# A change to a kernel

A Trainium2 kernel in Tile. Each change is traced through the code before it is run; then its result is given, and at the end why.

## The inputs

From the reference program:

~~~python
D_MODEL = 1024
BATCH = 1
SEQ = 512
DEPTH = 2
CHUNK = 64
N_MIXERS = 2
HEAD_SIZE = 64
N_HEADS = D_MODEL // HEAD_SIZE
D_FF = 4 * D_MODEL
CONV_WIDTH = 3
D_DECAY_LORA = 64
D_AAA_LORA = 64
D_MV_LORA = 32
D_GATE_LORA = 160
N_CONV_LAYERS = (DEPTH + 1) // 2
N_RWKV_LAYERS = DEPTH // 2
N_VRES = max(N_RWKV_LAYERS - 1, 0)
N_MOD = 6
NORM_EPS = 1e-6
GN_EPS = 64e-5
N_A_LAYERS = DEPTH // 2
N_B_LAYERS = DEPTH - N_A_LAYERS
GDN_HEADS = 8
GDN_DK = 128
GDN_DV = 128
GDN_KDIM = GDN_HEADS * GDN_DK
GDN_VDIM = GDN_HEADS * GDN_DV
QKV_DIM = 2 * GDN_KDIM + GDN_VDIM
GDN_PROJ_DIM = QKV_DIM + GDN_VDIM + 2 * GDN_HEADS
CONV_WIDTH_2 = 4
SB_HEADS = 8
SB_DH = D_MODEL // SB_HEADS
SB_DIM = SB_HEADS * SB_DH
Q_BLOCK = 128
D_FF_2 = -(-8 * D_MODEL // (3 * 256)) * 256
EPS = 1e-6
_drawn_inputs = setup_inputs
def setup_inputs(seed=0):
    out = dict(first_inputs(seed))
    for name, value in second_inputs(seed + 1).items():
        if name != "x":
            out[name + "_2"] = value
    return out
def setup_inputs(seed=0):
    import zlib
    import numpy as np
    out = dict(_drawn_inputs(seed))
    spreads = {}
    factors = {'rw_w1': 8.0,
     'rw_w2': 8.0,
     'rw_a0': 7.363,
     'rw_a1': 7.137,
     'rw_a2': 7.176,
     'rw_k_k': 2.97,
     'rw_ln_w': 7.011,
     'rw_ln_b': 8.0,
     'attn_norm_2': 5.245,
     'ffn_norm_2': 5.213,
     'gdn_o_gain_2': 8.0,
     'kv_norm_2': 24.507,
     'k_gain_2': 24.186,
     'sb_q_gain_2': 23.656}
    for name, (base, spread) in spreads.items():
        noise = np.random.default_rng([zlib.crc32(name.encode()), seed]).standard_normal(out[name].shape)
        drawn = base * np.exp(spread * noise) if base else spread * noise
        out[name] = __import__('jax').numpy.asarray(drawn.astype(out[name].dtype))
    for name, factor in factors.items():
        out[name] = (out[name] * factor).astype(out[name].dtype)
    return out
~~~

## The kernel

This version passes the check below. Parts that the changes do not touch are left out, as marked.

~~~python
from contextlib import ExitStack
import numpy as np
import concourse.bass as bass
import concourse.tile as tile
from concourse import mybir
from concourse._compat import with_exitstack
F32 = mybir.dt.float32
F32R = mybir.dt.float32r
AF = mybir.ActivationFunctionType
ALU = mybir.AluOpType
P = 128
S = 512
D = 1024
KD = 8
# ... lines 15 to 17 left out
def _vec_names():
# ... lines 19 to 28 left out
    names += ["w0", "a0", "k_k", "k_a", "r_k", "ln_w", "ln_b"]
    names += ["attn_norm0", "attn_norm1", "ffn_norm0", "ffn_norm1", "kv_norm"]
    names += [f"gconv{j}{t}" for j in range(4) for t in "qkv"]
    names.append("cc")
    return names
VEC = {n: i * KD for i, n in enumerate(_vec_names())}
NVEC = len(VEC) * KD
VEC_OG = NVEC
VEC_KG = NVEC + 1
VEC_QG = NVEC + 2
NVEC += 3
CST = {}
_c = 0
# ... lines 42 to 48 stand in the diff
NCST = _c
def _consts():
    c = np.zeros((P, NCST), np.float32)
    i = np.arange(P)
    def put(n, a):
        o, w = CST[n]
        c[:, o:o + w] = a
    blk = (i[:, None] // 64) == (i[None, :] // 64)
    put("ident", np.eye(P))
    put("bd1", blk)
    put("hsel", blk[:, ::64])
    put("bdc", np.eye(P) - blk / 64.0)
    put("bdm", blk / 64.0)
    put("strict_bd", blk & (i[:, None] < i[None, :]))
    put("incl_st", (i[:, None] % 64) <= i[None, :64])
    put("addm", np.where(i[None, :] >= i[:, None], 0.0, NEG))
# ... lines 65 to 74 stand in the diff
    kt = k // P
    return np.ascontiguousarray(w.reshape(kt, P, m // bc, bc).transpose(2, 1, 0, 3)).reshape(m // bc, P, kt * bc)
def _cols(*ws, width=P):
    n = ws[0].shape[1] // width
    return np.concatenate([w[:, j * width:(j + 1) * width] for j in range(n) for w in ws], axis=1)
def _feat(v):
    return np.asarray(v).reshape(KD, P).T
def layout(I):
    I = {k: np.asarray(v) for k, v in I.items()}
    A = {}
    A["x"] = np.ascontiguousarray(I["x"][0].T.reshape(KD, P, S).transpose(1, 0, 2))
    vec = np.zeros((P, NVEC), np.float32)
    def put(n, v):
        vec[:, VEC[n]:VEC[n] + KD] = _feat(v)
# ... lines 89 to 126 left out
        sl = slice(m * P, (m + 1) * P)
# ... lines 128 to 154 left out
NRAW = 4
NSPL = 2
PSB = {"mm": 2, "pA": 2, "pB": 2, "pC": 1, "pO": 1}
class Ctx:
    pass
class Kern:
    def __init__(self, ctx, tc, A, out):
        self.ctx, self.tc, self.nc, self.A, self.out = ctx, tc, tc.nc, A, out
        self.const = ctx.enter_context(tc.tile_pool(name="const", bufs=1))
        self.wp = ctx.enter_context(tc.tile_pool(name="wp", bufs=3))
        self.pp = ctx.enter_context(tc.tile_pool(name="pp", bufs=1, space=bass.MemoryType.PSUM))
# ... lines 166 to 179 left out
    def C(self, n):
        if n in self.fill:
            return self.fill[n][:, :]
        o, w = CST[n]
        return self.cst[:, o:o + w]
    def V(self, n, k=None):
        o = VEC[n]
        return self.vec[:, o:o + KD] if k is None else self.vec[:, o + k:o + k + 1]
    def phase(self, name):
        st = ExitStack()
        self.tmp = st.enter_context(self.tc.tile_pool(name="t" + name, bufs=2))
        return st
    def t(self, pool, tag, shape=(P, S), dt=F32, bufs=None):
        if tag in ("c0", "c1", "c2"):
            bufs = 1
        return pool.tile(list(shape), dt, tag=tag, name=tag, bufs=bufs)
    def ps(self, tag):
        return self.pp.tile([P, S], F32, tag=tag, name=tag, bufs=PSB[tag])
    def psa(self, tag="pA"):
        return self.ps("pA")
    def psm(self):
        return self.ps("mm")
    def wstream(self, src, kt=KD):
        nc = self.nc
        for ap in src:
            raw = self.t(self.wp, "raw", (P, KD, P), F32, NRAW)
            rv = raw[:, :kt, :]
            nc.sync.dma_start(rv, ap.rearrange("p (k c) -> p k c", k=kt))
            yield self.wsplit(rv, kt)
    def wsplit(self, rv, kt=KD, n=P):
        hi = self.t(self.wp, "whi", (P, KD, P), F32R, NSPL)[:, :kt, :n]
        lo = self.t(self.wp, "wlo", (P, KD, P), F32R, NSPL)[:, :kt, :n]
        self.split(rv, hi, lo)
        return hi, lo
    def mm(self, w, ahi, alo, ps=None, kt=KD, start=True, stop=True, msz=P):
        nc = self.nc
        hi, lo = w
# ... lines 217 to 227 left out
        ps = [self.psm(), self.psm()]
# ... lines 229 to 234 left out
    def tiles(self, ws, n, ahi, alo):
        for p in self.mm2(ws, ahi, alo):
            yield p
        for _ in range(n - 2):
            yield self.mm(next(ws), ahi, alo)
    def pmul(self, out, a, b, op=ALU.mult):
        self.nc.gpsimd.tensor_tensor(out, a, b, op)
# ... lines 242 to 245 left out
        hi = [self.t(pool, f"{tag}h{k}", (P, S), F32R, bufs) for k in range(n)]
        lo = [self.t(pool, f"{tag}l{k}", (P, S), F32R, bufs) for k in range(n)]
# ... lines 248 to 258 left out
        for kk in range(2):
# ... lines 260 to 268 left out
        ps = self.psa("adaps")
# ... lines 270 to 274 left out
        for _ in range(n):
# ... lines 276 to 286 left out
    def rstd(self, ps, eps, out=None, scale=-0.5, tag="t1"):
        nc = self.nc
        l = self.t(self.tmp, tag)
        nc.scalar.activation(l, ps, AF.Ln, bias=self.C(eps))
        r = out if out is not None else self.t(self.tmp, "t2" if tag == "t1" else "c2")
        nc.scalar.activation(r, l, AF.Exp, scale=scale)
        return r
# ... lines 294 to 296 left out
        nc.scalar.activation(t, r, AF.Square, scale=float(np.sqrt(0.5)))
        nc.vector.scalar_tensor_tensor(t, ps, eps, t, ALU.add, ALU.mult)
        nc.vector.scalar_tensor_tensor(r, t, 1.5, r, ALU.subtract, ALU.mult, reverse0=True)
        return r
    def norm_rstd(self, out=None):
        ps = self.psa("normps")
# ... lines 303 to 307 left out
        sh, sc = self.mod[i][3 * j], self.mod[i][3 * j + 1]
        G = self.t(self.tmp, "G", (P, KD))
        nc.vector.scalar_tensor_tensor(G, sc, 1.0, self.V(f"norm_g{i}{j}"), ALU.add, ALU.mult)
        hi, lo = (None, None) if keep is not None else self.acts(pool, tag)
# ... lines 312 to 321 left out
        hi, lo = self.acts(pool, tag)
# ... lines 323 to 326 left out
    def add_x(self, ps, m, gate=None, last=None):
# ... lines 328 to 335 left out
        nc, A = self.nc, self.A
# ... lines 337 to 370 left out
        ws = self.tiles(self.wstream([self.A[name][b] for b in range(8)]), 8, yh, yl)
# ... lines 372 to 374 left out
    def out_proj2(self, name, pool, tag, Y, gate=None):
        src = self.A[name]
# ... lines 377 to 383 left out
        raw = self.t(self.wp, "raw", (P, KD, P), F32, NRAW)
        self.nc.sync.dma_start(raw, src[:, :, n * P:].rearrange("b p c -> p b c"))
        hi, lo = self.wsplit(raw)
# ... lines 387 to 390 left out
    def mlp(self, i):
        nc, A = self.nc, self.A
        with self.phase("mlp"), self.tc.tile_pool(name="mlp", bufs=1) as pool:
# ... lines 394 to 407 left out
            def down(q, g):
                ws = self.wstream([A["mw2"][(i * 4 + q) * 8 + b] for b in range(8)])
                for m in range(KD):
                    ps = self.mm(next(ws), *g)
# ... lines 412 to 414 left out
            prev = up(0)
            for q in range(1, 4):
                cur = up(q)
                down(q - 1, prev)
                prev = cur
            down(3, prev)
    def table(self, after=None, name="natural_log_exp_and_others"):
        if after is None:
            self.nc.scalar.preload_act_table_set(name)
# ... lines 424 to 499 stand in the diff
                self.rwkv_proj(pool, scr, mr, nrm)
            yk = outer.enter_context(tc.tile_pool(name="ry", bufs=1))
            Y = [self.t(yk, f"y{k}") for k in range(KD)]
            with self.phase("rb"), tc.tile_pool(name="rb", bufs=1) as pool:
                self.table(self.last_act)
                omk = self.t(pool, "omk", (P, KD))
                nc.vector.tensor_scalar(omk, self.V("k_a"), -1.0, 1.0, ALU.mult, ALU.add)
                one65 = self.t(pool, "one65", (P, 8, 65))
# ... lines 508 to 522 stand in the diff
    def rwkv_proj(self, pool, scr, mr, nrm):
        nc, A = self.nc, self.A
        tt, stt, ts = nc.vector.tensor_tensor, nc.vector.scalar_tensor_tensor, nc.vector.tensor_scalar
        act = nc.scalar.activation
        def T(tag, shape=(P, S), bufs=1):
            return self.t(pool, tag, shape, F32, bufs)
        rr = self.norm_rstd()
        sh, scl = self.mod[1][0], self.mod[1][1]
        G = self.t(self.tmp, "G", (P, KD))
        stt(G, scl, 1.0, self.V("norm_g10"), ALU.add, ALU.mult)
        h = [T(f"hh{k}", (P, S + 1)) for k in range(KD)]
        xx = [T(f"xx{k}") for k in range(KD)]
        mv = self.acts(pool, "mv")
        def mixk(j, k, hi, lo):
# ... lines 537 to 549 left out
        def lora(j, c0, ns, ps, start=True, stop=True):
            w = []
            for n in ns:
                raw = self.t(self.wp, "raw", (P, KD, P), F32, NRAW)[:, :, :n]
# ... lines 554 to 556 left out
            for k in range(KD):
                hi, lo = (self.t(pool, "lx" + x, (P, S), F32R, 3) for x in "hl")
# ... lines 559 to 607 left out
        ws = self.tiles(self.wstream(wk), 8, *mr)
        for m in range(2):
            kout(m, next(ws))
        pw = self.ps("pB")
        lora(1, 0, (P,), (pw,), stop=False)
        kout(2, next(ws))
        lora(4, P, (P,), (pw,), start=False)
        kout(3, next(ws))
        Tw, Ta = small(AF.Tanh, pw[0:64, :]), small(AF.Copy, pw[64:P, :])
        pg, pg2 = self.ps("pB"), self.ps("pC")
# ... lines 618 to 630 left out
        for m in range(5, 8):
            lora2(2 * m - 10)
            lora2(2 * m - 9)
            kout(m, next(ws))
        lora2(6)
        lora2(7)
        with ExitStack() as es:
            for i in sig:
                es.enter_context(self.tc.issue_after(i.ins))
            self.last_act = act(nrm[:, :, :], nrm[:, :, :], AF.Sqrt)
        nc.vector.reciprocal(nrm[:, :, :], nrm[:, :, :])
        ws = self.tiles(self.wstream(wv), 8, *mv)
        mix(0, mr)
        for m in range(KD):
            t = self.t(self.tmp, "t2")
# ... lines 646 to 795 stand in the diff
                                                                   space=bass.MemoryType.DRAM) as dp:
            rb = self.t(pool, "rfin")
            self.norm_rstd(rb)
            fa = self.t(pool, "fa", (P, KD))
            nc.vector.tensor_tensor(fa, self.V("final_g"), self.V("attn_norm0"), ALU.mult)
            ah, al = self.gained(pool, lambda k: fa[:, k:k + 1], "a")
            for k in range(KD):
                nc.vector.scalar_tensor_tensor(self.x[k], self.x[k], self.V("final_g", k), rb, ALU.mult, ALU.mult)
                self.sumsq(k, k == 0)
            r12 = self.t(pool, "r12")
            self.norm_rstd(r12)
            nc.vector.tensor_tensor(r12, r12, rb, ALU.mult)
# ... lines 808 to 815 left out
            pt = self.psa("gt")
            for c in range(4):
                nc.tensor.matmul(pt[:, c * 16:(c + 1) * 16], ab[:, c * P:(c + 1) * P], self.C("ident")[:16, :16],
                                 start=True, stop=True)
            nat = self.t(pool, "gnat", (P, 4, 16))
            nc.scalar.copy(nat, pt[:, :64].rearrange("p (c h) -> p c h", c=4))
            beta = self.t(pool, "beta", (P, 4, 8))
            self.sigmoid(beta, nat[:, :, 0:8])
            hd = self.t(pool, "hd", (P, 16))
# ... lines 825 to 831 left out
            pt = self.psa("gt")
# ... lines 833 to 835 left out
            ngc = self.t(pool, "ngc", (P, 4, 8))
            gc = pt[:, 0:32].rearrange("p (c h) -> p c h", c=4)
            nc.scalar.activation(ngc, gc, AF.Copy, scale=-1.0)
            kdc = self.t(pool, "kdc", (P, 4, 8))
            nc.vector.tensor_tensor(kdc, pt[:, 32:64].rearrange("p (c h) -> p c h", c=4), ngc, ALU.add)
            nc.scalar.activation(kdc, kdc, AF.Exp)
            pr = self.psa("gr")
            for c in range(4):
                nc.tensor.matmul(pr[0:8, c * P:(c + 1) * P], g[:, c, :], self.C("tri_incl"), start=True, stop=True)
            gcr = self.t(pool, "gcr", (8, S))
            nc.scalar.copy(gcr, pr[0:8, :])
            ber = self.t(pool, "ber", (8, S))
            self.sigmoid(ber, ab[0:8, :])
            rows = dp.tile([2, 8, S], F32, name="rows")
            nc.sync.dma_start(rows[0], gcr)
# ... lines 851 to 863 stand in the diff
        e = self.t(pool, tag, shape)
        nc.scalar.activation(e, z, AF.Abs)
        nc.scalar.activation(e, e, AF.Exp, scale=-1.0)
        nc.scalar.activation(e, e, AF.Ln, bias=self.C("one"))
        nc.vector.scalar_tensor_tensor(out, z, 0.0, e, ALU.max, ALU.add)
        return e
    def sigmoid(self, e, c, eng=None):
        nc = self.nc
        n = e.shape[0]
        (eng or nc.gpsimd).tensor_scalar(e, c, -40.0, None, ALU.max)
        nc.scalar.activation(e, e, AF.Exp, scale=-1.0)
        nc.scalar.activation(e, e, AF.Ln, bias=self.C("one")[:n])
        nc.scalar.activation(e, e, AF.Exp, scale=-1.0)
    def silu(self, pool, c):
# ... lines 878 to 884 stand in the diff
            return self.t(pool, tag, shape, F32, bufs)
        def v3(a):
            return a.rearrange("p (c t) -> p c t", c=4)
        gcb, beb = T("gcb"), T("beb")
        nc.sync.dma_start(gcb, rows[0, hd:hd + 1, :].to_broadcast([P, S]))
        nc.sync.dma_start(beb, rows[1, hd:hd + 1, :].to_broadcast([P, S]))
        egb = T("egb", bufs=2)
        nc.scalar.activation(egb, gcb, AF.Exp)
        tt(v3(gcb), v3(gcb), self.C("addm")[:, None, :].to_broadcast([P, 4, P]), ALU.add)
        Dm = T("Dm")
        for c in range(4):
            nc.scalar.activation(Dm[:, c * P:(c + 1) * P], gcb[:, c * P:(c + 1) * P], AF.Exp,
                                 bias=ngc[:, c, hd:hd + 1])
        s = {}
        for t in "qkv":
# ... lines 900 to 908 left out
            if t != "v":
                sq = self.t(self.tmp, "t0")
                nc.scalar.activation(sq, c, AF.Square)
                pn = self.psa("pn")
                nc.tensor.matmul(pn, self.C("ones1"), sq, start=True, stop=True)
                rr = self.rstd(pn, "eps6")
                stt(c, c, 128.0 ** -0.5 if t == "q" else 1.0, rr, ALU.mult, ALU.mult)
        ps = self.mm(next(ws), ah, al)
# ... lines 917 to 921 left out
        tt(kb, k, beb, ALU.mult)
        LT, At = T("LT"), T("At", bufs=2)
        pk, pq = self.psa("pk"), self.psa("pq")
        for c in range(4):
            sl = slice(c * P, (c + 1) * P)
            nc.tensor.matmul(pk[:, sl], k[:, sl], kb[:, sl], start=True, stop=True)
            nc.tensor.matmul(pq[:, sl], k[:, sl], q[:, sl], start=True, stop=True)
        tt(At, pq, Dm, ALU.mult)
        tt(v3(Dm), v3(Dm), self.C("strict")[:, None, :].to_broadcast([P, 4, P]), ALU.mult)
        stt(LT, pk, -1.0, Dm, ALU.mult, ALU.mult)
        pk, pv = self.psa("pkt"), self.psa("pvt")
# ... lines 933 to 940 stand in the diff
            nc.scalar.activation(bv[:, sl], pv[:, sl], AF.Copy, scale=beta[:, c, hd:hd + 1])
# ... lines 942 to 948 stand in the diff
            sl = slice(c * P, (c + 1) * P)
            pp = self.ps("pC")
            pr, pu, pS = pp[:, 0:P], pp[:, P:2 * P], pp[:, 2 * P:3 * P]
            if c > 0:
                nc.tensor.matmul(pr, ke[:, sl], Sst, start=True, stop=True)
                rhs = T("rhs", (P, P), 2)
                tt(rhs, bv[:, sl], pr, ALU.subtract)
            else:
                rhs = bv[:, sl]
            nc.tensor.matmul(pu, XT[:, c], rhs, start=True, stop=True)
            U = T("U", (P, P), 2)
            nc.scalar.copy(U, pu)
            if c < 3:
                nc.tensor.matmul(pS, kd[:, sl], U, start=True, stop=True)
                Sn = T("S", (P, P), 2)
# ... lines 964 to 974 left out
        sq = self.t(self.tmp, "c1")
        nc.scalar.activation(sq, o, AF.Square)
        pn = self.ps("pC")
        nc.tensor.matmul(pn, self.C("ones128"), sq, start=True, stop=True)
        rr = self.rstd(pn, "eps6", tag="c1")
        tt(o, o, rr, ALU.mult)
        stt(o, o, self.vec[:, VEC_OG:VEC_OG + 1], z, ALU.mult, ALU.mult)
    def ffn(self, i, last=False):
        nc, A = self.nc, self.A
        with self.phase("ffn"), self.tc.tile_pool(name="ffn", bufs=1) as pool:
            rb = self.t(pool, "rb")
            ah, al = self.gained(pool, lambda k: self.V(f"ffn_norm{i}", k), "a")
            self.norm_rstd(rb)
            ws = self.tiles(self.wstream([A["fgu"][i * 44 + b] for b in range(44)]), 44, ah, al)
            def up(n):
                hh, hl = self.acts(pool, "g", bufs=2)
                for m in range(n):
                    pg, pu = next(ws), next(ws)
# ... lines 993 to 1022 left out
    def sb(self):
        nc, A, tc = self.nc, self.A, self.tc
        with self.phase("sb"), tc.tile_pool(name="sb", bufs=1) as pool:
# ... lines 1026 to 1034 left out
            O = [self.t(pool, f"o{k}") for k in range(KD)]
# ... lines 1036 to 1039 left out
    def sb_head(self, pool, h, ws, ka, qa, rb, qg, O):
        nc = self.nc
        tt, stt = nc.vector.tensor_tensor, nc.vector.scalar_tensor_tensor
        def T(tag, shape=(P, S), bufs=1):
            return self.t(pool, tag, shape, F32, bufs)
        def normed(ps, tag, gain):
            a = T(tag, bufs=2)
            tt(a, ps, rb, ALU.mult)
            sq = self.t(self.tmp, "t0")
            nc.scalar.activation(sq, a, AF.Square)
            pn = self.psa("pn")
            nc.tensor.matmul(pn, self.C("ones128"), sq, start=True, stop=True)
            rr = self.refine(self.rstd(pn, "eps6"), pn, 1e-6)
            stt(a, a, gain, rr, ALU.mult, ALU.mult)
            return a
        R = self.t
        k = normed(self.mm(next(ws), *ka), "sk", self.vec[:, VEC_KG:VEC_KG + 1])
        ps = self.mm(next(ws), *ka)
        v = T("sv")
        tt(v, ps, rb, ALU.mult)
        q = normed(self.mm(next(ws), *qa), "sq", qg)
# ... lines 1061 to 1067 stand in the diff
        acc = None
        att = [None] * 4
        ones, suf = self.sbc
        for i in range(3, -1, -1):
            n = S - i * P
            sl = slice(i * P, S)
            pz = self.ps("pB")
            nc.tensor.matmul(pz[:, :n], k[:, i * P:(i + 1) * P], q[:, sl], start=True, stop=True)
            sp = T("sp", bufs=2)
            l = self.softplus(sp[:, :n], pz[:, :n], pool, "sl", (P, n))
            tt(sp[:, 0:P], sp[:, 0:P], self.C("strict"), ALU.mult)
            la = T("la")
            stt(la[:, :n], pz[:, :n], 0.0, l, ALU.min, ALU.subtract)
            sh, sl_ = (self.t(pool, "sph" + x, (P, S), F32R, 2) for x in "hl")
            self.split(sp[:, :n], sh[:, :n], sl_[:, :n])
            pc = self.ps("pC")
            nc.tensor.matmul(pc[:, :n], suf, sh[:, :n], start=True, stop=False)
            nc.tensor.matmul(pc[:, :n], suf, sl_[:, :n], start=False, stop=acc is None)
            if acc is not None:
                ah, al = acc
# ... lines 1088 to 1105 left out
    def run(self, phases=None):
        self.start = self.phase("st")
        nc = self.nc
        on = (lambda n: phases is None or n in phases)
# ... lines 1110 to 1112 left out
        order = [(i, j, b) for i in range(2) for j in jord for b in range(4)]
# ... lines 1114 to 1166 left out
~~~

## The check

Each version is built for the chip and then run in the instruction-level simulator with its race detector on. The run must end, and the outputs must be finite and agree with the reference within bounds. A version can fail by a data race, a semaphore race, a deadlock, NaN or inf, wrong values, a read of memory that it has not written, or a refusal by the build. The simulator fills memory that was never written with NaN and refuses most reads of bytes that still belong to an earlier tile. Tile gives a tile its slot at its first write; tiles of one tag take their slots in the order in which the code first writes them, while other ready work may be reordered; a deadlock over slots is found when the kernel is built.

## Change 1, to the kernel above

~~~diff
--- before.py
+++ after.py
@@ -42,7 +42,7 @@
 for _n, _w in (
     ("ident", 128), ("bd1", 128), ("hsel", 2), ("bdc", 128), ("bdm", 128),
     ("strict_bd", 128), ("incl_st", 64), ("addm", 128), ("strict", 128), ("tri_incl", 128), ("suffix", 128),
-    ("lv16", 128), ("lv32", 128), ("lv64", 128),
+    ("lv2", 128), ("lv4", 128), ("lv8", 128), ("lv16", 128), ("lv32", 128), ("id64", 64), ("lc1", 64),
     ):
     CST[_n] = (_c, _w)
     _c += _w
@@ -65,10 +65,14 @@
     put("strict", i[:, None] < i[None, :])
     put("tri_incl", i[:, None] <= i[None, :])
     put("suffix", i[:, None] > i[None, :])
-    for b in (16, 32, 64):
+    for b in (1, 2, 4, 8, 16, 32):
         same = (i[:, None] // (2 * b)) == (i[None, :] // (2 * b))
         m = same & ((i[:, None] // b) % 2 == 1) & ((i[None, :] // b) % 2 == 0)
-        put(f"lv{b}", m)
+        if b > 1:
+            put(f"lv{b}", m)
+        else:
+            put("lc1", m.T[:, :64] + m.T[:, 64:])
+    put("id64", np.eye(P)[:, :64] + np.eye(P)[:, 64:])
     return c
 def _blocks(w, bc=P):
     k, m = w.shape
@@ -424,76 +428,60 @@
         else:
             with self.tc.issue_after(after.ins):
                 self.nc.scalar.preload_act_table_set(name)
-    def inv_scratch(self, dp, n, bufs=2):
-        nc = self.nc
-        sc = []
-        z = self.t(self.wp, "raw", (P, KD, P), F32, NRAW).rearrange("p k c -> p (k c)")[:, :129]
-        nc.gpsimd.memset(z, 0.0)
-        for i in range(bufs):
-            d1 = dp.tile([n * 129 * P], F32, name=f"ivd{i}")
-            d2 = dp.tile([n * 129 * P], F32, name=f"ive{i}")
-            nc.sync.dma_start(d2[:].rearrange("(n p c) -> p n c", n=n, p=P), z[:, None, :].to_broadcast([P, n, 129]))
-            sc.append((d1, d2))
-        return sc
-    def tri_inv(self, pool, sc, LT, n, top):
+    def inv_steps(self, pool, L1, LT, LB, n, XF, top, bufs=2):
         nc = self.nc
         tt = nc.vector.tensor_tensor
-        d1, d2 = sc
-        def diag(d):
-            return d[:].rearrange("(u z) -> u z", z=2064)[:, 0:2048].rearrange("u (r k) -> u r k", k=P)[:, :, 0:16]
-        def full(d):
-            return d[:].rearrange("(c z) -> c z", z=129 * P)[:, 0:P * P].rearrange("c (p k) -> p c k", k=P)
-        nm = 8 * n
-        nc.sync.dma_start(full(d1), LT)
-        M = self.t(pool, "ivM", (nm, 16, 16))
-        nc.sync.dma_start(M, diag(d1))
-        X16 = self.t(pool, "ivX16", (nm, 16, 16))
-        T16 = self.t(pool, "ivT16", (nm, 16, 16))
-        nc.gpsimd.memset(X16, 0.0)
-        nc.gpsimd.memset(X16.rearrange("p i j -> p (i j)")[:, 0:256:17], 1.0)
-        for j in range(15):
-            k = 15 - j
-            self.pmul(T16[:, :k, :j + 1], M[:, j, j + 1:][:, :, None].to_broadcast([nm, k, j + 1]),
-                      X16[:, j, :j + 1][:, None, :].to_broadcast([nm, k, j + 1]))
-            self.pmul(X16[:, j + 1:, :j + 1], X16[:, j + 1:, :j + 1], T16[:, :k, :j + 1], ALU.add)
-        nc.sync.dma_start(diag(d2), X16)
-        X = self.t(pool, "ivX", (P, n, P), bufs=2 if top == 32 else 1)
-        nc.sync.dma_start(X, full(d2))
-        XT = self.t(pool, "ivXT", (P, n, P), bufs=2)
-        def flip():
-            nc.vector.transpose(XT.rearrange("p n c -> p (n c)"), X.rearrange("p n c -> p (n c)"))
-        flip()
-        b = 16
-        while b <= top:
-            msk = self.C(f"lv{b}")[:, None, :].to_broadcast([P, 4, P])
-            for h in range(0, n, 4):
-                def prod(lhsT, rhs, o):
-                    ps = self.ps("pB").rearrange("p (n c) -> p n c", n=4)
-                    for q in range(4):
-                        nc.tensor.matmul(ps[:, q], lhsT[:, h * (lhsT is not T) + q], rhs[:, o + q], start=True, stop=True)
-                    return ps
-                T = None
-                pt = prod(LT, X, h)
-                T = self.t(pool, "ivT", (P, 4, P))
-                tt(T, pt, msk, ALU.mult)
-                if b > 16:
-                    p2 = prod(T, XT, h)
-                if b < top:
-                    p1 = prod(XT, T, 0)
-                    tt(X[:, h:h + 4], p1, X[:, h:h + 4], ALU.add)
-                if b > 16:
-                    tt(XT[:, h:h + 4], p2, XT[:, h:h + 4], ALU.add)
-            if b == 16:
-                flip()
+        X = self.t(pool, "ivX", (P, n, 64), bufs=bufs)
+        XT = self.t(pool, "ivXT", (P, n, 64), bufs=bufs)
+        def flip(o, i):
+            nc.vector.transpose(o.rearrange("p n c -> p (n c)"), i.rearrange("p n c -> p (n c)"))
+        def halves(ps):
+            v = ps.rearrange("p (e n c) -> p e n c", e=2, n=n)
+            return v[:, 0], v[:, 1]
+        self.pmul(XT, L1, self.C("id64")[:, None, :].to_broadcast([P, n, 64]), ALU.add)
+        flip(X, XT)
+        yield
+        yield
+        b = 2
+        while b <= 32:
+            pt, p2 = halves(self.ps("pB"))
+            msk = self.C(f"lv{b}").rearrange("p (h c) -> p h c", h=2)[:, None, :, :].to_broadcast([P, n, 2, 64])
+            T = self.t(pool, "ivT", (P, n, 2, 64))
+            for q in range(n):
+                nc.tensor.matmul(pt[:, q], LB[:, q], X[:, q], start=True, stop=True)
+            yield
+            tt(T, pt[:, :, None, :].to_broadcast([P, n, 2, 64]), msk, ALU.mult)
+            yield
+            for q in range(n):
+                nc.tensor.matmul(p2[:, q], T[:, q].rearrange("p h c -> p (h c)"), XT[:, q], start=True, stop=True)
+            yield
+            if b == 32 and top == 64:
+                p1, pe = halves(self.ps("pB"))
+                for q in range(n):
+                    nc.tensor.matmul(p1[0:64, q], XT[0:64, q], T[0:64, q, 0, :], start=True, stop=True)
+                tt(X[0:64], X[0:64], p1[0:64], ALU.add)
+            if b < 32:
+                tt(XT, XT, p2, ALU.add)
+                flip(X, XT)
+            else:
+                for h in range(2):
+                    pr = slice(64 * h, 64 * h + 64)
+                    tt(XF[pr, :, pr], XT[pr], p2[pr], ALU.add)
+            yield
             b *= 2
-        return XT
+        if top == 64:
+            for q in range(n):
+                nc.tensor.matmul(p1[64:P, q], LT[0:64, q, 64:P], X[0:64, q], start=True, stop=True)
+            nc.scalar.copy(X[64:P], p1[64:P])
+            for q in range(n):
+                nc.tensor.matmul(pe[0:64, q], X[64:P, q], XF[64:P, q, 64:P], start=True, stop=True)
+            nc.scalar.copy(XF[0:64, :, 64:P], pe[0:64])
     def rwkv(self):
         nc, A, tc = self.nc, self.A, self.tc
         with ExitStack() as outer:
             dp = outer.enter_context(tc.tile_pool(name="rd", bufs=1, space=bass.MemoryType.DRAM))
             scr = {n: [dp.tile([P, S], F32, name=f"s{n}{m}") for m in range(KD)] for n in "kvwag"}
             keep = outer.enter_context(tc.tile_pool(name="rk", bufs=1))
-            sc = self.inv_scratch(dp, 4)
             nrm = self.t(keep, "nrm", (P, KD, 8))
             mr = self.acts(keep, "mr")
             with self.phase("ra"), tc.tile_pool(name="ra", bufs=1) as pool:
@@ -508,15 +496,13 @@
                 nc.gpsimd.memset(one65, 1.0)
                 nc.gpsimd.memset(one65[:, :, 0:1], 0.0)
                 bds, q = {}, 0
-                for n in ("A", "B", "K", "V", "NB", "NK"):
-                    bds[n] = [self.t(pool, f"bd{n}{i}", (P, 4, 2, 64)) for i in range(1 if n in "BK" else 2)]
+                for n in ("A", "B", "K", "V", "NB", "NK", "X", "S", "U"):
+                    bds[n] = [self.t(pool, f"bd{n}{i}", (P, 1 if n in "SU" else 4, 2, 64))
+                              for i in range(1 if n in "BK" else 2)]
                     for z in bds[n]:
                         (nc.vector if q % 2 else nc.gpsimd).memset(z, 0.0)
                         q += 1
-                ws = self.tiles(self.wstream([A["rkv"][b] for b in range(8)]), 8, *mr)
-                self.nunit = 0
-                for m in range(KD):
-                    self.wkv_pair(pool, m, next(ws), scr, sc, bds, nrm, omk, one65, Y)
+                self.wkv(pool, self.wstream([A["rkv"][b] for b in range(8)]), mr, scr, bds, nrm, omk, one65, Y)
                 self.sqtag = "c0"
                 self.out_proj2("rwo", keep, "mr", Y, self.mod[1][2])
                 self.sqtag = "t0"
@@ -646,150 +632,275 @@
             nc.scalar.copy(t, next(ws))
             nc.sync.dma_start(scr["v"][m], t)
             gate2(m)
-    def wkv_pair(self, pool, m, rps, scr, sc, bds, nrm, omk, one65, Y):
-        nc = self.nc
-        tt, stt = nc.vector.tensor_tensor, nc.vector.scalar_tensor_tensor
-        act = nc.scalar.activation
+    def wkv(self, pool, ws, mr, scr, bds, nrm, omk, one65, Y):
+        nc = self.nc
+        tt, stt, ts = nc.vector.tensor_tensor, nc.vector.scalar_tensor_tensor, nc.vector.tensor_scalar
+        act, mmul = nc.scalar.activation, nc.tensor.matmul
         DEC = float(np.exp(-0.5))
+        pr, un, wq = {}, {}, [next(ws)]
         def T(tag, shape=(P, S), bufs=1):
             return self.t(pool, tag, shape, F32, bufs)
         def v3(t):
             return t.rearrange("p (c t) -> p c t", c=8)
         def f2(t):
             return t.rearrange("p c t -> p (c t)")
-        k, a, v = T("ldk"), T("lda", bufs=2), T("ldv", bufs=2)
-        lw = T("ldw", (P, 8, 65))
-        nc.gpsimd.memset(lw[:, :, 0:1], 0.0)
-        nc.sync.dma_start(lw[:, :, 1:65], v3(scr["w"][m][:]))
-        for t, n in ((k, "k"), (a, "a"), (v, "v")):
-            nc.sync.dma_start(t, scr[n][m])
-        r = T("rr")
-        nc.scalar.copy(r, rps)
-        cs, cm = T("cs", (P, 8, 65)), T("cm", (P, 8, 65))
-        nc.vector.tensor_tensor_scan(f2(cs), f2(one65), f2(lw), 0.0, ALU.mult, ALU.add)
-        tt(cm, cs, cs[:, :, 32:33].to_broadcast([P, 8, 65]), ALU.subtract)
-        ep, em = cs, lw[:, :, 1:65]
-        act(ep, cm, AF.Exp, scale=-DEC)
-        act(em, cm[:, :, 1:65], AF.Exp, scale=DEC)
-        fc = T("fc", (P, 8), 2)
-        tt(fc[:, 0:7], cm[:, 0:7, 64], cm[:, 1:8, 0], ALU.subtract)
-        act(fc[:, 0:7], fc[:, 0:7], AF.Exp, scale=-DEC)
-        pn = self.psa()
-        nb = T("nb")
-        nv = nrm[:, m, :][:, :, None].to_broadcast([P, 8, 64])
-        nc.scalar.copy(v3(nb), nv)
-        for c in range(4):
-            sl = slice(c * P, (c + 1) * P)
-            nc.tensor.matmul(pn[:, sl], nb[:, sl], self.C("ident"), start=True, stop=True)
-        kk = nb
-        stt(kk, k, self.V("k_k", m), pn, ALU.mult, ALU.mult)
-        k2 = T("k2", bufs=2)
-        act(k2, a, AF.Identity, scale=self.V("k_a", m), bias=omk[:, m:m + 1])
-        tt(k2, k2, k, ALU.mult)
-        ar = T("ar", (P, 8, 2, 64), 2)
-        stt(ar[:, :, 0, :], v3(kk), -1.0, ep[:, :, 0:64], ALU.mult, ALU.mult)
-        tt(ar[:, :, 1, :], v3(r), ep[:, :, 1:65], ALU.mult)
-        bo = r
-        stt(bo, r, self.V("r_k", m), k2, ALU.mult, ALU.mult)
-        pb = self.psa("pb")
-        nc.tensor.matmul(pb, self.C("bd1"), bo, start=True, stop=True)
-        bov = T("bov", bufs=2)
-        tt(bov, pb, v, ALU.mult)
-        tt(a, kk, a, ALU.mult)
-        tt(v3(a), v3(a), em, ALU.mult)
-        tt(v3(k2), v3(k2), em, ALU.mult)
-        yps = self.ps("pO")
-        st = None
-        for u in range(2):
-            st = self.wkv_half(pool, u, a, k2, v, ar, fc, sc, bds, yps, st)
-        g = T("ldg")
-        nc.sync.dma_start(g, scr["g"][m])
-        y = self.t(self.tmp, "c0")
-        nc.scalar.copy(y, yps)
-        pc = self.ps("pC")
-        nc.tensor.matmul(pc, self.C("bdc"), y, start=True, stop=True)
-        sq = self.t(self.tmp, "c1")
-        act(sq, pc, AF.Square)
-        yc = self.t(self.tmp, "c0")
-        nc.scalar.copy(yc, pc)
-        pv = self.ps("pC")
-        nc.tensor.matmul(pv, self.C("bdm"), sq, start=True, stop=True)
-        rr = self.rstd(pv, "epsg", tag="c1")
-        tt(yc, yc, rr, ALU.mult)
-        act(yc, yc, AF.Identity, bias=self.V("ln_b", m), scale=self.V("ln_w", m))
-        self.pmul(yc, yc, bov, ALU.add)
-        self.pmul(Y[m], g, yc)
-    def wkv_half(self, pool, u, a, k2, v, ar, fc, sc, bds, yps, Sb):
-        nc = self.nc
-        tt, stt, ts = nc.vector.tensor_tensor, nc.vector.scalar_tensor_tensor, nc.vector.tensor_scalar
-        def T(tag, shape=(P, S), bufs=1):
-            return self.t(pool, tag, shape, F32, bufs)
-        def v3(t):
-            return t.rearrange("p (c t) -> p c t", c=8)
-        un = self.nunit
-        self.nunit += 1
-        bd = {n: b[un % len(b)] for n, b in bds.items()}
-        c4 = slice(4 * u, 4 * u + 4)
-        def diag(n, src):
+        def diag(u, n, src):
+            z = bds[n][u % len(bds[n])]
             for h in range(2):
-                pr = slice(64 * h, 64 * h + 64)
-                (nc.scalar.copy if h else nc.vector.tensor_copy)(bd[n][pr, :, h, :], src[pr])
-        LT, MakT = T("LT", (P, 4, P), 2), T("MakT", (P, 4, P), 3)
-        MrbT, MrkT = T("MrbT", (P, 4, 64), 3), T("MrkT", (P, 4, 64), 3)
-        sbd4 = self.C("strict_bd").rearrange("p (h t) -> p h t", h=2)[:, None, :, :].to_broadcast([P, 4, 2, 64])
-        inc4 = self.C("incl_st")[:, None, :].to_broadcast([P, 4, 64])
-        for n, src, dA, dR in (("B", a, LT, MrbT), ("K", k2, MakT, MrkT)):
-            diag(n, v3(src)[:, c4, :])
-            pg = self.psa("pg")
+                p = slice(64 * h, 64 * h + 64)
+                (nc.scalar.copy if h else nc.vector.tensor_copy)(z[p, :, h, :], src[p])
+            return z.rearrange("p c h t -> p c (h t)")
+        def proj(m):
+            hi, lo = wq.pop()
+            ps = pr[m, "r"] = self.psm()
+            for k in range(KD):
+                if k == 4 and m < KD - 1:
+                    wq.append(next(ws))
+                for j, (a, b) in enumerate(((hi, mr[0]), (hi, mr[1]), (lo, mr[0]))):
+                    mmul(ps, a[:, k, :], b[k], start=k == 0 and j == 0, stop=k == KD - 1 and j == 2)
+                    yield
+        def factors(m):
+            k, a, v = T("ldk"), T("lda", bufs=2), T("ldv", bufs=2)
+            lw = T("ldw", (P, 8, 65))
+            nc.gpsimd.memset(lw[:, :, 0:1], 0.0)
+            nc.sync.dma_start(lw[:, :, 1:65], v3(scr["w"][m][:]))
+            for t, n in ((k, "k"), (a, "a"), (v, "v")):
+                nc.sync.dma_start(t, scr[n][m])
+            yield
+            yield
+            nb = T("nb")
+            nc.scalar.copy(v3(nb), nrm[:, m, :][:, :, None].to_broadcast([P, 8, 64]))
+            cs = T("cs", (P, 8, 65))
+            nc.vector.tensor_tensor_scan(f2(cs), f2(one65), f2(lw), 0.0, ALU.mult, ALU.add)
+            mid = T("mid", (P, 8))
+            nc.vector.tensor_copy(mid, cs[:, :, 32])
+            yield
+            pn = self.psa()
             for c in range(4):
-                nc.tensor.matmul(pg[:, c * P:(c + 1) * P], bd[n][:, c].rearrange("p h t -> p (h t)"),
-                                 ar[:, 4 * u + c].rearrange("p a t -> p (a t)"), start=True, stop=True)
-            p4 = pg.rearrange("p (c a t) -> p c a t", c=4, a=2)
-            tt(dA.rearrange("p c (h t) -> p c h t", h=2), p4[:, :, 0:1, :].to_broadcast([P, 4, 2, 64]), sbd4, ALU.mult)
-            tt(dR, p4[:, :, 1, :], inc4, ALU.mult)
-        XT = self.tri_inv(pool, sc[un % 2], LT, 4, 32)
-        diag("A", ar[:, c4, 0, :])
-        for src, n in ((a, "NB"), (k2, "NK"), (v, "V")):
-            pt = self.psa("pt")
-            for c in range(2):
-                nc.tensor.matmul(pt[:, c * P:(c + 1) * P], src[:, (2 * u + c) * P:(2 * u + c + 1) * P],
-                                 self.C("ident"), start=True, stop=True)
-            p4 = pt[:, 0:256].rearrange("p (c h f) -> p c h f", c=2, h=2)
-            for e in range(2):
+                nc.tensor.transpose(pn[:, c * P:(c + 1) * P], nb[:, c * P:(c + 1) * P], self.C("ident"))
+            yield
+            self.pmul(cs, cs, mid[:, :, None].to_broadcast([P, 8, 65]), ALU.subtract)
+            kk = nb
+            stt(kk, k, self.V("k_k", m), pn, ALU.mult, ALU.mult)
+            k2 = T("k2", bufs=2)
+            act(k2, a, AF.Identity, scale=self.V("k_a", m), bias=omk[:, m:m + 1])
+            yield
+            yield
+            self.pmul(k2, k2, k)
+            fc = T("fc", (P, 8), 2)
+            tt(fc[:, 0:7], cs[:, 0:7, 64], cs[:, 1:8, 0], ALU.subtract)
+            ep = lw
+            act(ep, cs, AF.Exp, scale=-DEC)
+            yield
+            yield
+            em = cs[:, :, 1:65]
+            act(fc[:, 0:7], fc[:, 0:7], AF.Exp, scale=-DEC)
+            act(em, em, AF.Exp, scale=DEC)
+            self.pmul(a, kk, a)
+            ar = T("ar", (P, 8, 2, 64), 2)
+            stt(ar[:, :, 0, :], v3(kk), -1.0, ep[:, :, 0:64], ALU.mult, ALU.mult)
+            yield
+            yield
+            self.pmul(v3(a), v3(a), em)
+            r = T("rr")
+            nc.scalar.copy(r, pr.pop((m, "r")))
+            yield
+            yield
+            tt(ar[:, :, 1, :], v3(r), ep[:, :, 1:65], ALU.mult)
+            yield
+            yield
+            stt(r, r, self.V("r_k", m), k2, ALU.mult, ALU.mult)
+            yield
+            pb = self.psa("pb")
+            mmul(pb, self.C("bd1"), r, start=True, stop=True)
+            yield
+            self.pmul(v3(k2), v3(k2), em)
+            bov = T("bov", bufs=2)
+            tt(bov, pb, v, ALU.mult)
+            pr[m] = a, k2, v, ar, fc, bov
+            yield
+            yield
+            for u in (2 * m, 2 * m + 1):
+                yield from gram(u, a, k2, ar)
+        def gram(u, a, k2, ar):
+            c4 = slice(4 * (u % 2), 4 * (u % 2) + 4)
+            sbd4 = self.C("strict_bd").rearrange("p (h t) -> p h t", h=2)[:, None, :, :].to_broadcast([P, 4, 2, 64])
+            inc4 = self.C("incl_st")[:, None, :].to_broadcast([P, 4, 64])
+            LT, MakT = T("LT", (P, 4, P), 2), T("MakT", (P, 4, P), 3)
+            MrbT, MrkT = T("MrbT", (P, 4, 64), 3), T("MrkT", (P, 4, 64), 3)
+            L1 = T("L1", (P, 4, 64), 2)
+            for n, src, dA, dR in (("B", a, LT, MrbT), ("K", k2, MakT, MrkT)):
+                z = diag(u, n, v3(src)[:, c4, :])
+                yield
+                pg = self.psa("pg")
+                for c in range(4):
+                    mmul(pg[:, c * P:(c + 1) * P], z[:, c], ar[:, c4][:, c].rearrange("p a t -> p (a t)"),
+                         start=True, stop=True)
+                yield
+                p4 = pg.rearrange("p (c a t) -> p c a t", c=4, a=2)
+                if n == "B":
+                    tt(L1, p4[:, :, 0, :], self.C("lc1")[:, None, :].to_broadcast([P, 4, 64]), ALU.mult)
+                tt(dA.rearrange("p c (h t) -> p c h t", h=2), p4[:, :, 0:1, :].to_broadcast([P, 4, 2, 64]), sbd4,
+                   ALU.mult)
+                tt(dR, p4[:, :, 1, :], inc4, ALU.mult)
+                yield
+                yield
+            un[u] = LT, L1, MakT, MrbT, MrkT
+        def inverse(u):
+            LT, L1 = un[u][:2]
+            XF = bds["X"][u % 2].rearrange("p c h t -> p c (h t)")
+            yield from self.inv_steps(pool, L1, LT, LT, 4, XF, 32, 1)
+        def copies(u):
+            a, k2, v, ar = pr[u // 2][:4]
+            un[u, "A"] = diag(u, "A", ar[:, 4 * (u % 2):4 * (u % 2) + 4, 0, :])
+            V = un[u, "V"] = T("V", (P, 4, 64), 2)
+            yield
+            for src, n in ((a, "NB"), (k2, "NK"), (v, "V")):
+                pt = self.psa("pt")
+                z = bds[n][u % 2]
+                for c in range(2):
+                    o, i = pt[:, c * P:(c + 1) * P], src[:, (2 * (u % 2) + c) * P:(2 * (u % 2) + c + 1) * P]
+                    if n == "V":
+                        mmul(o, i, self.C("bdc"), start=True, stop=True)
+                    else:
+                        nc.tensor.transpose(o, i, self.C("ident"))
+                yield
+                p4 = pt[:, 0:256].rearrange("p (c h f) -> p c h f", c=2, h=2)
+                for e in range(2):
+                    for h in range(2):
+                        p, pe = slice(64 * h, 64 * h + 64), p4[64 * e:64 * e + 64, :, h, :]
+                        nc.scalar.copy(z[p, e::2, h, :], pe)
+                        if n == "V":
+                            nc.scalar.copy(V[p, e::2, :], pe)
+                yield
+                yield
+                yield
+        def chain(u):
+            MakT, MrbT, MrkT = un[u][2:]
+            ar, fc = pr[u // 2][3:5]
+            V, A = un[u, "V"], un[u, "A"]
+            XF, VB, NB, NK = (bds[n][u % 2].rearrange("p c h t -> p c (h t)") for n in ("X", "V", "NB", "NK"))
+            if u % 2 == 0:
+                pr["y"] = self.ps("pO")
+                pr["S"] = None
+            yps = pr["y"]
+            late = []
+            for c in range(4):
+                cg = 4 * (u % 2) + c
+                pp = self.ps("pC")
+                pr1, pu, pS = pp[:, 0:64], pp[:, 64:P], pp[:, P:P + 64]
+                if cg > 0:
+                    S0, S0b = pr["S"]
+                    mmul(pr1, A[:, c], S0, start=True, stop=False)
+                mmul(pr1, MakT[:, c], V[:, c], start=cg == 0, stop=True)
+                yield
+                rhs = T("rhs", (P, 64), 2)
+                nc.scalar.copy(rhs, pr1)
+                yield
+                mmul(pu, XF[:, c], rhs, start=True, stop=True)
+                yield
+                U, Ub = T("U", (P, 64), 2), bds["U"][cg % 2][:, 0]
+                nc.vector.tensor_copy(U, pu)
                 for h in range(2):
-                    nc.scalar.copy(bd[n][64 * h:64 * h + 64, e::2, h, :], p4[64 * e:64 * e + 64, :, h, :])
-        bdm = {n: bd[n].rearrange("p c h t -> p c (h t)") for n in ("A", "V", "NB", "NK")}
-        for c in range(4):
-            cg = 4 * u + c
-            pp = self.ps("pC")
-            pr1, pu, pS = pp[:, 0:P], pp[:, P:2 * P], pp[:, 2 * P:3 * P]
-            if cg > 0:
-                nc.tensor.matmul(pr1, bdm["A"][:, c], Sb, start=True, stop=False)
-            nc.tensor.matmul(pr1, MakT[:, c], bdm["V"][:, c], start=cg == 0, stop=True)
-            rhs = T("rhs", (P, P), 2)
-            nc.scalar.copy(rhs, pr1)
-            nc.tensor.matmul(pu, XT[:, c], rhs, start=True, stop=True)
-            U = T("U", (P, P), 2)
-            nc.vector.tensor_copy(U, pu)
-            if cg < 7:
-                nc.tensor.matmul(pS, bdm["NK"][:, c], bdm["V"][:, c], start=True, stop=False)
-                nc.tensor.matmul(pS, bdm["NB"][:, c], U, start=False, stop=True)
+                    nc.scalar.copy(Ub[64 * h:64 * h + 64, h], pu[64 * h:64 * h + 64])
                 f = fc[:, cg:cg + 1]
-                Sn = T("S", (P, P), 2)
+                if 0 < cg < 7:
+                    Sf = T("Sf", (P, 64))
+                    act(Sf, S0, AF.Copy, scale=f)
+                yield
+                if cg < 7:
+                    mmul(pS, NK[:, c], V[:, c], start=True, stop=False)
+                    mmul(pS, NB[:, c], U, start=False, stop=True)
+                def out(c=c, cg=cg, Ub=Ub, S0b=S0b if cg else None):
+                    yo = yps[:, cg * 64:(cg + 1) * 64]
+                    mmul(yo, VB[:, c], MrkT[:, c], start=True, stop=False)
+                    if cg > 0:
+                        mmul(yo, S0b, ar[:, cg, 1, :], start=False, stop=False)
+                    mmul(yo, Ub.rearrange("p h t -> p (h t)"), MrbT[:, c], start=False, stop=True)
+                late.append(out)
                 if cg > 0:
-                    Sf = T("Sf", (P, P), 2)
-                    nc.scalar.activation(Sf, Sb, AF.Copy, scale=f)
-                    stt(Sn, pS, f, Sf, ALU.mult, ALU.add)
-                else:
-                    ts(Sn, pS, f, None, ALU.mult)
-            yo = yps[:, cg * 64:(cg + 1) * 64]
-            nc.tensor.matmul(yo, bdm["V"][:, c], MrkT[:, c], start=True, stop=False)
-            if cg > 0:
-                nc.tensor.matmul(yo, Sb, ar[:, cg, 1, :], start=False, stop=False)
-            nc.tensor.matmul(yo, U, MrbT[:, c], start=False, stop=True)
-            if cg < 7:
-                Sb = Sn
-        return Sb
+                    while late:
+                        late.pop(0)()
+                yield
+                if cg < 7:
+                    Sn = T("S", (P, 64), 2)
+                    if cg > 0:
+                        stt(Sn, pS, f, Sf, ALU.mult, ALU.add)
+                    else:
+                        ts(Sn, pS, f, None, ALU.mult)
+                    Snb = bds["S"][cg % 2][:, 0]
+                    for h in range(2):
+                        nc.scalar.copy(Snb[64 * h:64 * h + 64, h], Sn[64 * h:64 * h + 64])
+                    pr["S"] = Sn, Snb.rearrange("p h t -> p (h t)")
+                yield
+        def norm(m):
+            yps, bov = pr["y"], pr[m][5]
+            g = T("ldg")
+            nc.sync.dma_start(g, scr["g"][m])
+            sq = self.t(self.tmp, "c1")
+            act(sq, yps, AF.Square)
+            yield
+            yield
+            yield
+            pv = self.psm()
+            mmul(pv, self.C("bdm"), sq, start=True, stop=True)
+            yield
+            rr = self.rstd(pv, "epsg", tag="c1")
+            yield
+            yield
+            yc = self.t(self.tmp, "c0")
+            tt(yc, yps, rr, ALU.mult)
+            act(yc, yc, AF.Identity, bias=self.V("ln_b", m), scale=self.V("ln_w", m))
+            yield
+            yield
+            self.pmul(yc, yc, bov, ALU.add)
+            yield
+            yield
+            self.pmul(Y[m], g, yc)
+        tc = self.tc
+        seen = len(nc.cur_bb.bb.instructions)
+        last = {}
+        engines = (nc.tensor.engine, nc.vector.engine, nc.scalar.engine, nc.gpsimd.engine)
+        nosync = mybir.DependencyInfo(mybir.DependencyClass.NoSync, mybir.DependencyReason.DATA)
+        def step(g):
+            if g is None:
+                return None
+            return g if next(g, self) is not self else None
+        NU = 2 * KD
+        W = 12
+        G = C = K = I = R = N = None
+        projs = [proj(m) for m in range(KD)]
+        for s in range(-2 * W - 5 - 24, NU * W + 8):
+            u, o = s // W, s % W
+            if o == 0:
+                C = chain(u) if 0 <= u < NU else None
+                K = copies(u + 1) if 0 <= u + 1 < NU else None
+                I = inverse(u + 1) if 0 <= u + 1 < NU else None
+                if u % 2 == 0 and u >= 2:
+                    N = norm(u // 2 - 1)
+            if (s + 29) % 24 == 0 and 0 <= (s + 29) // 24 < KD:
+                G = factors((s + 29) // 24)
+            I = step(I)
+            C = step(C)
+            N = step(N)
+            G = step(G)
+            K = step(K)
+            I = step(I)
+            C = step(C)
+            K = step(K)
+            N = step(N)
+            G = step(G)
+            if (s + 49) % 24 == 0 and 0 <= (s + 49) // 24 < KD:
+                R = projs[(s + 49) // 24]
+            R = step(R)
+            ins = nc.cur_bb.bb.instructions
+            for i in ins[seen:]:
+                if i.engine in engines:
+                    p = last.get(i.engine)
+                    if p is not None:
+                        tc.add_manual_dep(i, p, nosync, reason="slot order")
+                    last[i.engine] = i.name
+            seen = len(ins)
     def gdn(self):
         nc, A, tc = self.nc, self.A, self.tc
         with self.phase("gd"), tc.tile_pool(name="gd", bufs=1) as pool, tc.tile_pool(name="gdd", bufs=1,
@@ -851,13 +962,15 @@
             nc.sync.dma_start(rows[1], ber)
             O = [self.t(pool, f"o{k}") for k in range(KD)]
             ws = self.wstream([A["gin"][b] for b in range(32)])
-            sc = self.inv_scratch(dp, 4)
+            xf = [self.t(pool, f"xf{i}", (P, 4, P)) for i in range(2)]
+            for z in xf:
+                nc.gpsimd.memset(z, 0.0)
             pads = {t: [self.t(pool, f"pad{t}{i}", (P, S + 3)) for i in range(1)] for t in "qkv"}
             for t in "qkv":
                 for pdt in pads[t]:
                     nc.gpsimd.memset(pdt[:, 0:3], 0.0)
             for hd_ in range(8):
-                self.gdn_head(pool, hd_, ws, ah, al, r12, pads, rows, sc[hd_ % 2], beta, ngc, kdc, O)
+                self.gdn_head(pool, hd_, ws, ah, al, r12, pads, rows, xf[hd_ % 2], beta, ngc, kdc, O)
             self.out_proj2("gout", pool, "a", O)
     def softplus(self, out, z, pool, tag, shape, zlin=None):
         nc = self.nc
@@ -878,7 +991,7 @@
         e = self.t(self.tmp, "t2")
         self.sigmoid(e, c)
         self.nc.vector.tensor_tensor(c, c, e, ALU.mult)
-    def gdn_head(self, pool, hd, ws, ah, al, r12, pads, rows, sc, beta, ngc, kdc, O):
+    def gdn_head(self, pool, hd, ws, ah, al, r12, pads, rows, XT, beta, ngc, kdc, O):
         nc = self.nc
         tt, stt, ts = nc.vector.tensor_tensor, nc.vector.scalar_tensor_tensor, nc.vector.tensor_scalar
         def T(tag, shape=(P, S), bufs=1):
@@ -933,8 +1046,8 @@
         kd, bv = T("kd", bufs=2), T("bv", bufs=2)
         for c in range(4):
             sl = slice(c * P, (c + 1) * P)
-            nc.tensor.matmul(pk[:, sl], k[:, sl], self.C("ident"), start=True, stop=True)
-            nc.tensor.matmul(pv[:, sl], v[:, sl], self.C("ident"), start=True, stop=True)
+            nc.tensor.transpose(pk[:, sl], k[:, sl], self.C("ident"))
+            nc.tensor.transpose(pv[:, sl], v[:, sl], self.C("ident"))
         for c in range(4):
             sl = slice(c * P, (c + 1) * P)
             nc.scalar.activation(kd[:, sl], pk[:, sl], AF.Copy, scale=kdc[:, c, hd:hd + 1])
@@ -942,7 +1055,14 @@
         tt(q, q, egb, ALU.mult)
         ke = T("ke", bufs=2)
         tt(ke, kb, egb, ALU.mult)
-        XT = self.tri_inv(pool, sc, v3(LT), 4, 64)
+        LB = T("LB", (P, 4, P))
+        self.pmul(LB, v3(LT), self.C("bd1")[:, None, :].to_broadcast([P, 4, P]))
+        L1 = T("L1", (P, 4, 64))
+        for h in range(2):
+            pr = slice(64 * h, 64 * h + 64)
+            tt(L1[pr], v3(LT)[pr, :, pr], self.C("lc1")[pr, None, :].to_broadcast([64, 4, 64]), ALU.mult)
+        for _ in self.inv_steps(pool, L1, v3(LT), LB, 4, XT, 64):
+            pass
         po = self.ps("pO")
         Sst = None
         for c in range(4):
@@ -1061,7 +1181,7 @@
         pv = self.psa("pv")
         for c in range(4):
             sl = slice(c * P, (c + 1) * P)
-            nc.tensor.matmul(pv[:, sl], v[:, sl], self.C("ident"), start=True, stop=True)
+            nc.tensor.transpose(pv[:, sl], v[:, sl], self.C("ident"))
         vn = T("vn", bufs=2)
         nc.scalar.copy(vn, pv)
         po = self.ps("pO")
~~~

### Trace

1. Hunks in order.
 - Constants: `lv64` goes; `lv2`, `lv4`, `lv8`, `id64`, `lc1` come in.
 - `inv_scratch` and `tri_inv` (DRAM round trips) become the generator `inv_steps`, on tags `ivX`, `ivXT`, `ivT` and PSUM `pB`.
 - `rwkv`: `bds` gains `X`, `S`, `U`; the per-pair loop becomes `self.wkv`.
 - `wkv`: generators `proj`, `factors`, `gram`, `inverse`, `copies`, `chain`, `norm`, interleaved by a slot loop with `W = 12` and NoSync order edges. PSUM tags are `mm`, `pA`, `pB`, `pC`, `pO`.
 - `gdn`: `xf` tiles, `LB`, `L1`, and transposes in place of identity matmuls. `sb_head`: the same transpose swap.

2. Are the new masks defined before use? The loop over (1, 2, 4, 8, 16, 32) puts `lv2` to `lv32`, and b = 1 puts `lc1` as `m.T[:, :64] + m.T[:, 64:]`, 64 wide. `id64` is 64 wide. Every name in CST is filled, and `lv64` has no printed reader left.

3. `inv_steps`, n = 4. `halves` cuts 512 columns into 2 x 4 x 64, one bank. `pt` is written with complete start/stop groups, is read into `T`, then `p2` is written. A later start clears bits only, not data, so `pt` is safe. Does `flip` suffice, given that the Vector transpose works on 32x32 blocks? It runs for b up to 16, when the inverse is block diagonal by 32; at b = 32 only XT-side products are formed into `XF`. The 32-block flip is enough.

4. The `top == 64` tail: `p1[64:P]` comes from `LT[0:64, q, 64:P]` and `X[0:64, q]`, contraction rows 0-63, output partitions 64-127, both operands starting at 0. `pe[0:64]` comes from operands starting at 64. `X[0:64]` was completed by the `p1[0:64]` addition. All names are written before reading.

5. `bds["X"]` and `xf` are memset to zero, and `inv_steps` fills only diagonal quarters (plus the upper one for gdn). Off-diagonal quarters of `XF` are therefore written bytes.

6. Step counts. `chain` yields 6 times per chunk, 24 in all; C is stepped twice per slot, 24 per window. `inverse` yields 2 + 5 x 4 = 22. `copies` yields 1 + 3 x 4 = 13. `proj` yields 24 and R steps once per slot over 24 slots. Each fits.

7. Does `factors` meet a finished `proj`? `proj(0)` starts at s = -49 and issues its last matmul at s = -26. `factors(0)` starts at s = -29, and `pr.pop((m, "r"))` is in its 11th step, s = -24. That order holds, with 24-slot periods for later pairs. `gram(0)` ends near s = -14 and `inverse(0)` starts at s = -12, so `un[0]` exists.

8. `chain` arithmetic. `pr1`, `pu`, `pS` are three column ranges of one `pC` bank; each group is closed before the next opens. `S0b` is bound as a default argument at definition, so the late output at cg = 0 takes None. `bds["S"][cg % 2]` and `bds["U"][cg % 2]` alternate: `out` for chunk 0 runs in chunk 1, before chunk 2 rewrites U[0]. V is centred by `bdc` in `copies`; y is linear in V along the value dimension, so dropping the old `bdc` product on y is consistent, and `bov` still uses the raw v.

9. Which `pO` tile does `norm` read? At o = 0 the loop makes `C = chain(u)`, and for even u >= 2 `N = norm(u // 2 - 1)`. Both are generators, so no body line runs at creation. Then the order is `I = step(I)`, `C = step(C)`, `N = step(N)`.

10. Slot s = 24, u = 2. `step(C)` runs `chain(2)` to its first yield. Since `u % 2 == 0`, it executes `pr["y"] = self.ps("pO")`, a new tile for pair 1. Next, `step(N)` runs the first lines of `norm(0)`: `yps, bov = pr["y"], pr[m][5]`. The dictionary key "y" has no pair index, so `yps` is pair 1's new tile, not pair 0's. Nothing saves the old tile elsewhere.

11. Has that new tile been written by then? Its only writers are `yo = yps[:, cg * 64:(cg + 1) * 64]` matmuls in `out`. These run only under `if cg > 0`, so the first comes in the fifth step of chunk 1, C's 11th step, slot s = 29. `act(sq, yps, AF.Square)` is traced at s = 24, and `tt(yc, yps, rr, ALU.mult)` comes in N's 8th step, slot s = 27. Both precede every write of that tile, for all 512 columns.

12. Could reordering put the writes first? The reads are traced before the writes, so tracking makes the later matmuls wait for the reads. The added order edges also hold each compute engine to traced order. The tile has no slot from a write at that point; with `pO` at one buffer, the bytes beneath hold pair 0's finished y, which belongs to the earlier tile. Numerically that could look right, but the check refuses such a read.

13. Is the case repeated? It occurs at u = 2, 4, ..., 14. Only at u = 16 is C None, so `norm(7)` gets its right tile. For m = 0 to 6 the wrong tile is read.

14. Remaining places. `mm` rotation: `norm` writes `pv` at s = 26 + 24m, after `proj(m + 2)` was read at s = 24 + 24m, so no slot cycle shows. GpSimd operations (`pmul`) take SBUF operands only. Vector operations use one PSUM input each, as the Trainium skill's PSUM page requires. The fp32 transposes in `copies`, gdn and sb write fp32 PSUM regions and never accumulate.

15. Weighing: the one finding is certain on every schedule. `norm(0)` reads the fresh `pO` tile before its first write, while the bytes still belong to pair 0's tile. A build refusal of a read with no writer is a lesser possibility, and wrong values would need the simulator to let the read through. The forecast is a refused read of a tile not yet written.

Verdict before the run: it reads memory that it has not written, or goes out of bounds (chance of passing: 8 in 100).

### Result

The version deadlocked.

~~~text
DeadlockException: Deadlock detected!
Tile ldg_7263 (needed by I-7264, InstDMACopy from kernel.py::839) is waiting for a slot of tag 'ldg' (without tag= or offset=, a tile's tag is its name) of pool 'rb' (bufs=1); all of that tag's slots are held by ldg_6775.
Tile raw_8494 (needed by I-8495, InstDMACopy from kernel.py::211) is waiting for a slot of tag 'raw' (without tag= or offset=, a tile's tag is its name) of pool 'wp' (bufs=4); all of that tag's slots are held by raw_6542, raw_7030, raw_7518, raw_8006.
Tile ldk_7169 (needed by I-7175, InstDMACopy from kernel.py::668) is waiting for a slot of tag 'ldk' (without tag= or offset=, a tile's tag is its name) of pool 'rb' (bufs=1); all of that tag's slots are held by ldk_6681.
Tile lda_7170 (needed by I-7176, InstDMACopy from kernel.py::668) is waiting for a slot of tag 'lda' (without tag= or offset=, a tile's tag is its name) of pool 'rb' (bufs=2); all of that tag's slots are held by lda_6237, lda_6682.
Tile ldv_7171 (needed by I-7177, InstDMACopy from kernel.py::668) is waiting for a slot of tag 'ldv' (without tag= or offset=, a tile's tag is its name) of pool 'rb' (bufs=2); all of that tag's slots are held by ldv_6238, ldv_6683.
Tile ivXT_6550 (needed by I-6551, InstTensorTensor from kernel.py::245) is waiting for a slot of tag 'ivXT' (without tag= or offset=, a tile's tag is its name) of pool 'rb' (bufs=1); all of that tag's slots are held by ivXT_6296.
Tile MrbT_6477 (needed by I-6505, InstTensorTensor from kernel.py::745) is waiting for a slot of tag 'MrbT' (without tag= or offset=, a tile's tag is its name) of pool 'rb' (bufs=3); all of that tag's slots are held by MrbT_6092, MrbT_6120, MrbT_6378.
If the tiles on a line above must be live at the same time, raise bufs= for their tag or give some of them another tag.
  line 1282, in kernel: with tile.TileContext(nc) as tc:
~~~

## Trying a fix

The message shows the three `MrbT` slots held by 6092, 6120 and 6378 (units 0 to 2 by creation order) when 6477, unit 3's, is written. `gram(3)` writes it in the 29th step of `factors(1)`, s = 9. Unit 0's tile is last read by `out` in C's 23rd step, s = 11, which needs the Vector copy of U at s = 10. The "slot order" edges put that copy behind the s = 9 write: a cycle. `MrbT` needs four slots; `MrkT`, written at s = 11 after that `out`, fits three. Waiting loads and `ivXT_6550` are later work behind it. Trace steps 10 and 11 name a second fault, hidden here: `norm` takes the next pair's `pO` tile. Keying "y" by pair repairs that without moving a slot.

~~~diff
--- before.py
+++ after.py
@@ -728,5 +728,5 @@
             inc4 = self.C("incl_st")[:, None, :].to_broadcast([P, 4, 64])
             LT, MakT = T("LT", (P, 4, P), 2), T("MakT", (P, 4, P), 3)
-            MrbT, MrkT = T("MrbT", (P, 4, 64), 3), T("MrkT", (P, 4, 64), 3)
+            MrbT, MrkT = T("MrbT", (P, 4, 64), 4), T("MrkT", (P, 4, 64), 3)
             L1 = T("L1", (P, 4, 64), 2)
             for n, src, dA, dR in (("B", a, LT, MrbT), ("K", k2, MakT, MrkT)):
@@ -782,7 +782,7 @@
             XF, VB, NB, NK = (bds[n][u % 2].rearrange("p c h t -> p c (h t)") for n in ("X", "V", "NB", "NK"))
             if u % 2 == 0:
-                pr["y"] = self.ps("pO")
+                pr["y", u // 2] = self.ps("pO")
                 pr["S"] = None
-            yps = pr["y"]
+            yps = pr["y", u // 2]
             late = []
             for c in range(4):
@@ -835,5 +835,5 @@
                 yield
         def norm(m):
-            yps, bov = pr["y"], pr[m][5]
+            yps, bov = pr["y", m], pr[m][5]
             g = T("ldg")
             nc.sync.dma_start(g, scr["g"][m])
~~~

Unit 4's successors then reuse `MrbT` only after their chain has ended, and `norm(0)` reads its own `pO` tile by s = 27, before the next first write at s = 29. `bov` is rewritten at s = 27 before a GpSimd read at s = 28, but that read waits on nothing later, so no cycle. The extra slot costs 1 KiB per partition, less than the removed inverse scratch freed in `rb`. Space in `gdn` and left-out lines remain the risk. Chance of passing: 77 in 100.

The patched version passed the check.

The run confirms that the build no longer deadlocks with four `MrbT` slots and the pair-keyed `pO` tile together; it proves neither hunk alone, and the patched version was not run on a chip. The patch cures the fault and gives up only the fourth slot's space. The forecast's "Unit 4's successors" is wrong: from unit 4 on, each unit reuses the slot of the unit four earlier. The same clash would come back at every later odd unit: with three slots, unit 5's write at s = 33 needs unit 2's `out` at s = 35. Tracing the `MrbT` write of each odd unit from 3 on after the `out` that last reads the tile of the unit three earlier would be another repair.

## Why change 1 failed

When all of a tag's slots are held, a new tile waits until some holder's last reader is done, and the loop's `tc.add_manual_dep(i, p, nosync, reason="slot order")` holds each of the four compute engines to traced order. If each holder's last reader needs work traced after the waiting write on the same engine, the build cannot go on. The rule comes from the code and the message.

Before the change, `wkv_pair` traced each half to its end before the next one, so three `MrbT` slots sufficed.

The second fault has its own rule: a generator that starts late must get its own pair's tile, by a key per pair or by a reference taken in time, since a shared key holds whatever was stored last.

On a chip. The build stops while the instructions are being ordered, so no program exists and nothing reaches a chip.

The trace in hindsight. Steps 6 and 7 fell short. Step 6 said "Each fits", which holds for the four generators it counted, but it did not count `factors` and `gram`. Step 7 checked only that data exists before it is read, and it misplaced the end of `gram(0)`: that is step 27 of G, at s = -16, not near s = -14, so its conclusion stands. No step placed the writes of `MrbT` against the last read in `out`.

Step 14 looked for a slot cycle on `mm` only, and misplaced `pv`: it is in norm's step 4, at s = 25, not s = 26. Step 11's "8th step" is the 7th; s = 27 stands.

The fault of steps 9 to 13 is real in the code. Its outcome alone was not run, since the build stopped first and the patched version mends it together with the slot count. Step 15 ranked it first without clearing the build's slot ordering.

To carry over. Where a change interleaves generators and pins each engine to traced order, place on the slot timeline the first write of each tile of a rotated tag, from the (bufs+1)-th tile on, and the last read of the tile bufs earlier. If that read depends on later work on the writing engine, and no other slot of the tag can come free, the build deadlocks.
